# A change to a kernel

A Trainium2 kernel in raw Bass. Each change is traced through the code before it is run; then its result is given, and at the end why.

## The inputs

From the reference program:

~~~python
D_MODEL = 1024
BATCH = 1
SEQ = 1024
DEPTH = 1
EPS = 1e-6
POOL_WINDOWS = (2, 4, 8, 16)
POOL_GROUP = D_MODEL // 8
POOL_WIDTH = len(POOL_WINDOWS) * POOL_GROUP
DIL_PAIRS = ((128, 1), (512, 4), (2048, 16))
DIL_HEADS_PER_GROUP = 4
DIL_HEADS = len(DIL_PAIRS) * DIL_HEADS_PER_GROUP
DIL_HEAD_DIM = 64
DIL_QKV_WIDTH = DIL_HEADS * DIL_HEAD_DIM
DIL_OUT_WIDTH = DIL_HEADS_PER_GROUP * DIL_HEAD_DIM
REL_BUCKETS = 32
REL_MAX_DIST = 2048
SB_HEADS = 4
SB_HEAD_DIM = 128
SB_WIDTH = SB_HEADS * SB_HEAD_DIM
SB_BLOCK = 128
S5_WIDTH = D_MODEL // 2
S5_CH = 16
S5_GROUPS = S5_WIDTH // S5_CH
S5_STATE = 64
FFN_HIDDEN = ((8 * D_MODEL + 3 * 256 - 1) // (3 * 256)) * 256
N_BRANCHES = 4
IN_WIDTH = POOL_WIDTH + 3 * DIL_QKV_WIDTH + 3 * SB_WIDTH + S5_WIDTH
BRANCH_WIDTHS = (POOL_WIDTH, DIL_OUT_WIDTH, SB_WIDTH, S5_WIDTH)
BRANCH_WIDTH = sum(BRANCH_WIDTHS)
DN_HEAD_DIM = 128
DN_WIDTH = D_MODEL // 2
DN_HEADS = DN_WIDTH // DN_HEAD_DIM
SHORT_CONV = 4
GLA_VAL_DIM = 128
def setup_inputs(seed=0):
    out = dict(first_inputs(seed))
    for name, value in second_inputs(seed + 1).items():
        if name != "x":
            out[name + "_2"] = value
    return out
def setup_inputs(seed=0):
    import zlib
    import numpy as np
    out = dict(_drawn_inputs(seed))
    spreads = {}
    factors = {'pool_scale': 3.018,
     's5_a_re': 200.0,
     's5_a_im': 62.72,
     's5_log_dt': 64.0,
     's5_b_re': 64.0,
     's5_b_im': 64.0,
     's5_c_re': 64.0,
     's5_c_im': 64.0,
     'ffn_norm_g': 2.955}
    for name, (base, spread) in spreads.items():
        noise = np.random.default_rng([zlib.crc32(name.encode()), seed]).standard_normal(out[name].shape)
        drawn = base * np.exp(spread * noise) if base else spread * noise
        out[name] = jnp.asarray(drawn.astype(out[name].dtype))
    for name, factor in factors.items():
        out[name] = (out[name] * factor).astype(out[name].dtype)
    return out
~~~

## The kernel

This version passes the check below. Parts that the changes do not touch are left out, as marked.

~~~python
import math
import numpy as np
import concourse.bass as bass
from concourse import mybir
from concourse.alu_op_type import AluOpType as ALU
F32 = mybir.dt.float32
F32R = mybir.dt.float32r
I32 = mybir.dt.int32
ACT = mybir.ActivationFunctionType
AXX = mybir.AxisListType.X
T = 1024
NEG = -1.0e30
EPS = 1e-6
ALPHA = 2.0 ** 0.25
MAGIC = 12582912.0
FFN_CUT = (6, 8, 8)
PLAIN = (2, 3)
DILS = (1, 4, 16)
HN_ = (0, 2, 1, 3)
VCOLS = {}
_at = 0
for _n, _w in (("attn_g", 8), ("ffn_g", 8), ("fin_g", 8), ("ln0_g", 8), ("ln0_b", 8), ("ln1_g", 8), ("ln1_b", 8),
               ("ln2_g", 8), ("ln2_b", 8), ("pool_s", 4), ("s5_d", 4), ("c", 8), ("b_ada", 48), ("conv", 48),
               ("dn_g", 1), ("gla_bg", 2), ("gla_g", 1), ("fconv", 132), ("fconv_b", 44), ("alog", 4), ("dtb", 4),
               ("a_re", 16), ("a_im", 16), ("ldt", 16)):
    VCOLS[_n] = (_at, _w)
    _at += _w
NV = _at
def t5_buckets(dil):
    dist = np.arange(129) * dil
    df = np.maximum(dist, 1).astype(np.float32)
    large = 16 + (np.log(df / np.float32(16)) / np.float32(math.log(2048 / 16)) * np.float32(16)).astype(np.int32)
    large = np.minimum(large, 31)
    return np.where(dist < 16, dist, large)
def shape_constants():
    c = {}
    i = np.arange(128)
    c["ident"] = np.eye(128, dtype=np.float32)
    c["upper"] = (i[:, None] <= i[None, :]).astype(np.float32)
    c["negU"] = -(i[:, None] >= i[None, :]).astype(np.float32)
    c["mS"] = np.where(i[:, None] > i[None, :], 0.0, NEG).astype(np.float32)
    c["mT"] = np.where(i[:, None] <= i[None, :], 0.0, NEG).astype(np.float32)
    lev = np.zeros((7, 128, 128), np.float32)
    for l in range(7):
        s = 1 << l
        lev[l] = ((i[:, None] // s) % 2 == 1) & ((i[None, :] // s) == (i[:, None] // s) - 1)
    c["lev"] = np.concatenate([lev[0]] + [lev[l].T[:, i // (1 << l) % 2 == 1] for l in range(1, 7)], 1)
    c["mG"] = ((i[:, None] <= i[None, :]) & (i[:, None] // 64 == i[None, :] // 64)).astype(np.float32)
    c["scanm"] = np.broadcast_to((np.arange(T) % 64 != 0).astype(np.float32), (128, T))
    c["tpos"] = np.broadcast_to(np.arange(T, dtype=np.float32), (128, T))
    cnt = np.zeros((128, 4, 16), np.float32)
    for g, w in enumerate((2, 4, 8, 16)):
        cnt[:, g, :] = np.float32(1.0) / np.minimum(np.arange(16) + 1, w).astype(np.float32)
    c["cnt"] = cnt.reshape(128, 64)
    hot = np.zeros((32, 3, 384), np.float32)
    pen = np.full((128, 3, 384), NEG, np.float32)
    for g, d in enumerate(DILS):
        b = t5_buckets(d)
        for dist in range(129):
            hot[b[dist], g, dist + 127] = 1.0
            pen[:, g, dist + 127] = 0.0
    c["hot"] = np.concatenate([hot.reshape(32, 1152), np.zeros((96, 1152), np.float32)])
    c["pen"] = pen.reshape(128, 1152)[0:4]
    blk = np.where(i[:, None] // 64 == i[None, :] // 64, 0.0, NEG).astype(np.float32)
    c["blk"] = blk
# ... lines 66 to 72 stand in the diff
PROJ = [("small", 28)]
for _hp in range(2):
    PROJ += [("gq", 16 + _hp), ("gk", 18 + _hp), ("gv", 20 + 2 * _hp), ("gv", 21 + 2 * _hp)]
    _h = 2 * _hp
    PROJ += [("q", _h), ("k", 4 + _h), ("v", 8 + _h)] + [("z", 12 + _h)] * (_hp == 0)
    PROJ += [("gz", 24 + _h), ("gz", 25 + _h)]
    PROJ += [("q", _h + 1), ("k", 5 + _h), ("v", 9 + _h)] + [("z", 12 + _h)] * (_hp == 1) + [("z", 13 + _h)]
def weight_plan():
    plan = []
    def tiles(name, fts, kt, k0=0):
        for ft in fts:
            plan.append((name, ft, k0, kt))
    def merge(b, kt, beside=()):
        for ft in range(9):
            if ft < 8 and (b, ft) not in EARLY:
                plan.append(("w_gate", b * 8 + ft, 0, 8))
            if ft == 1:
                plan.extend(("w_in", x, 0, 8) for x in beside)
            if ft:
                plan.append((f"w_br{b}", ft - 1, 0, kt))
    def ups(name, plain):
        tiles(name, [x for i in range(plain) for x in (i, i + 22)], 8)
        for i in range(plain, 22):
            tiles(name, (i, i + 22), 8)
            plan.extend((name + s, i, 0, 8) for s in ("_s12", "_s34"))
    tiles("w_in", range(34, 38), 8)
    tiles("w_gate", [8 * b + ft for b, ft in EARLY_S5], 8)
    tiles("w_glu", [x for i in range(4) for x in (i, i + 4)], 4)
    merge(3, 4)
    tiles("w_in", range(0, 4), 8)
    merge(0, 4)
    tiles("w_in", [4, 5], 8)
    for g in range(3):
        tiles("w_in", [10 + 2 * g, 11 + 2 * g, 16 + 2 * g, 17 + 2 * g] + ([6 + 2 * g, 7 + 2 * g] if g < 2 else []), 8)
    tiles("w_gate", [8 * b + ft for b, ft in EARLY_DIL], 8)
    merge(1, 2, (22, 26, 30))
    for h in range(1, 4):
        tiles("w_in", [22 + h, 26 + h, 30 + h], 8)
    tiles("w_gate", [8 * b + ft for b, ft in EARLY_SB], 8)
    merge(2, 4)
    tiles("w_out", range(8), 8)
    ups("w_up", PLAIN[0])
    k0 = 0
    for n in FFN_CUT:
        tiles("w_down", range(8), n, k0)
        k0 += n
    tiles("w_down", range(8), n, k0 - n)
    tiles("w_in2", [ft for _, ft in PROJ], 8)
    tiles("w_o", range(8), 8)
    tiles("w_o", range(8), 8)
    ups("w_up2", PLAIN[1])
    k0 = 0
    for n in FFN_CUT:
        tiles("w_down2", range(8), n, k0)
        k0 += n
    return plan
PLAN = weight_plan()
RING = 3
KEPT = len(PLAN) - 5
def place(i):
    return i % RING if i < KEPT else RING + i - KEPT
def is_sums(i):
    return PLAN[i][0].endswith(("_s12", "_s34"))
def last_sums(i):
    for j in range(i + 1, min(i + 4, len(PLAN))):
        if PLAN[j][0].endswith("_s34"):
            return j
def used_part(i):
    if i + 2 < len(PLAN) and PLAN[i + 2][0].endswith("_s34"):
        return slice(4, 8)
    return slice(0, PLAN[i][3])
TB = 4 * T
SHARED = {
    "parts_hi": "xn_hi gx_hi ys5_hi yp_hi yd_hi ysb_hi mx_hi hn_hi f1_hi ln0_hi ox_hi ln1_hi f2_hi",
    "parts_lo": "xn_lo gx_lo ys5_lo yp_lo yd_lo ysb_lo mx_lo hn_lo f1_lo ln0_lo ox_lo ln1_lo f2_lo",
    "pe_sums": "x_ss f1_ss rfin_ss ln0_s ln0_ss ln1_s ln1_ss ln2_s ln2_ss ln2_total gn_ss unit_ss ada_mm bias_mm pool_mm G_mm",
    "pe_turned": "s5_ut s5_wt s5_yt yd_t dil_vT sb_vT abt_t tok kt_t gl_kT",
    "act_roots": "xn_rstd_ln xn_rstd f1_root_ln f1_root rfin_ln rfin ln0_root_ln ln0_root ln1_root_ln ln1_root ln2_root_ln ln2_root "
                 "gn_root_ln gn_root unit_root_ln unit_root",
    "act_squares": "x_sq sq t1_sq ln0_sq ln1_sq ln2_sq ln2_mu_sq gn_sq unit_sq",
# ... lines 153 to 203 left out
    def land(self, kind, *which):
        return self.count(kind, which, 16)
# ... lines 206 to 208 left out
    def then_inc(self, *a):
        return self
# ... lines 211 to 216 left out
    def dma_start(self, *a, **k):
        return self
# ... lines 219 to 245 left out
    def wait_ge(self, kind, *which):
        if (kind, which) == (self.own, (0,)):
            return
        name, value = self.signals.at(kind, which)
        if value > self.past.get(name, 0):
            self.e.wait_ge(self.signals.sems[name], value)
            self.past[name] = value
# ... lines 253 to 258 left out
    def next_product(self, name, ft, k0=0):
# ... lines 260 to 276 left out
def build(nc, A, out, scr, spill, bsc, hid):
    from contextlib import ExitStack
    ctx = ExitStack()
    with ctx:
        sig = Signals(lambda kind: ctx.enter_context(nc.semaphore(kind)))
        give, land = sig.give, sig.land
# ... lines 283 to 341 left out
        def begin_sp(sp, name, ft, k0=0):
# ... lines 343 to 346 left out
        def begin_act(act, name, ft, k0=0):
# ... lines 348 to 351 left out
        def begin_dve(dve, name, ft, k0=0):
# ... lines 353 to 698 left out
        def beside_pe(pe):
            def stream():
                for p, (name, ft) in enumerate(BESIDE):
                    done = ("s5_u", ft - 34) if name == "w_in" else ("gate", ft // 8, ft % 8)
# ... lines 703 to 708 left out
        def beside_act(act, slot):
            for kind, p in slot_events(slot, 6, 2):
# ... lines 711 to 713 left out
                else:
# ... lines 715 to 717 left out
                    else:
# ... lines 719 to 722 left out
                        act.e.activation(g_early, psum.of(BESIDE0 + p), ACT.Sigmoid).then_inc(*give("gate", ft // 8, ft % 8))
# ... lines 724 to 727 left out
        def beside_sp(sp, slot):
            for kind, p in slot_events(slot, 0, 0):
# ... lines 730 to 732 left out
                elif name == "w_gate" and p < len(BESIDE) - 1:
                    sp.wait_ge("gate", ft // 8, ft % 8)
                    sp.e.dma_start(spill[:, 18 + ft, :], g_early).then_inc(*land("gate_out", ft // 8, ft % 8))
# ... lines 736 to 1052 left out
                    for _ in range(2 if i < 8 else 5):
                        yield
                    m = mod[:, 8 * j:8 * j + 8]
                    dve.wait_ge("ada_mm", j)
                    if j in (1, 2, 4, 5):
                        dve.e.tensor_tensor(m, psum.of(f"ada{j}")[:, 0:8], vec("b_ada", 8 * j, 8), ALU.add).then_inc(*dve.step())
                        dve.wait_ge(*dve.last)
                        dve.e.tensor_scalar(m, m, 1.0, None, ALU.add).then_inc(*give("mod", j))
                    else:
                        dve.e.tensor_tensor(m, psum.of(f"ada{j}")[:, 0:8], vec("b_ada", 8 * j, 8), ALU.add).then_inc(*give("mod", j))
        def cond_pe(pe, j0):
            _, ada = COND[j0]
            for i in range(16):
                yield
                j = j0 + i // 8
                if i % 8 == 7:
                    for _ in range(2 if i < 8 else 5):
                        yield
                    ps = psum.take(pe, [3], f"ada{j}", ("mod", j))
                    pe.wait_ge("ada", j0, i)
                    for f in range(8):
                        ins = pe.e.matmul(ps[:, f:f + 1], ada[i // 8][:, f * 128:(f + 1) * 128], ones[:, 0:1], start=True, stop=True)
                    ins.then_inc(*give("ada_mm", j))
        SG = {3: [sgl[0], sgl[1]], 0: None, 1: None, 2: None}
        BEFORE = {0: 3, 1: 0, 2: 1}
        KT = {3: 4, 0: 4, 1: 2, 2: 4}
        def gate_buffer(b, ft):
            if b == 3:
                return g_early if ft == 0 else SG[3][(ft - 1) % 2]
            return SG[b][ft % 2]
        def merge_pe(pe, b, ys, branch=None, beside=iter(())):
            def gate(ft):
                if (b, ft) not in EARLY:
                    product(pe, dense, "w_gate", b * 8 + ft, XN, ("gate", b, ft))
            if b != 3:
                gate(0)
            for ft in range(8):
                if ft < 7:
                    gate(ft + 1)
                if ft == 0 and branch:
                    branch(pe)
                next(beside, None)
                product(pe, dense, f"w_br{b}", ft, ys, ("merged", 3, ft) if b == 3 else ("br", b, ft))
                next(beside, None)
                next(beside, None)
            for _ in beside:
                pass
        def merge_act(act, b, clear, branch=None, done=None):
            def gate(ft):
                if (b, ft) in EARLY:
                    return
                i = begin_act(act, "w_gate", b * 8 + ft)
                act.wait_ge("prod", i)
                if ft - 2 >= (1 if b == 3 else 0):
                    act.wait_ge("merged", b, ft - 2)
                else:
                    act.wait_ge(*clear)
                act.e.activation(gate_buffer(b, ft), psum.of(i), ACT.Sigmoid).then_inc(*give("gate", b, ft))
            if b != 3:
                gate(0)
            for ft in range(8):
                if ft < 7:
                    gate(ft + 1)
                if ft == 0 and branch:
                    branch(act)
                begin_act(act, f"w_br{b}", ft)
                if done:
                    done(act, ft)
        def merge_dve(dve, b, branch=None, beside=iter(()), done=None):
            def gate(ft):
                if (b, ft) not in EARLY:
                    begin_dve(dve, "w_gate", b * 8 + ft)
            if b != 3:
                gate(0)
            for ft in range(8):
                if ft < 7:
                    gate(ft + 1)
                if ft == 0 and branch:
                    branch(dve)
                next(beside, None)
                i = begin_dve(dve, f"w_br{b}", ft)
                g = gate_buffer(b, ft)
                dve.wait_ge("prod", i)
                dve.wait_ge("gate_in" if (b, ft) in EARLY and (b, ft) not in RESIDENT else "gate", b, ft)
                if b == 3:
                    dve.e.tensor_tensor(merged[:, ft, :], psum.of(i), g, ALU.mult).then_inc(*give("merged", b, ft))
                else:
                    dve.e.tensor_tensor(g, psum.of(i), g, ALU.mult).then_inc(*give("br", b, ft))
                    dve.wait_ge("br", b, ft)
                    dve.wait_ge("merged", BEFORE[b], ft)
                    dve.e.tensor_tensor(merged[:, ft, :], merged[:, ft, :], g, ALU.add).then_inc(*give("merged", b, ft))
                next(beside, None)
                next(beside, None)
                if done:
                    done(dve, ft)
            for _ in beside:
                pass
        def merge_sp(sp, b, clear, branch=None, beside=iter(())):
            def gate(ft):
                if (b, ft) not in EARLY:
                    begin_sp(sp, "w_gate", b * 8 + ft)
                elif (b, ft) not in RESIDENT:
                    if ft - 2 >= (1 if b == 3 else 0):
                        sp.wait_ge("merged", b, ft - 2)
                    else:
                        sp.wait_ge(*clear)
                    sp.wait_ge("gate_out", b, ft)
                    sp.e.dma_start(gate_buffer(b, ft), spill[:, 18 + 8 * b + ft, :]).then_inc(*land("gate_in", b, ft))
            if b != 3:
                gate(0)
            for ft in range(8):
                if ft < 7:
                    gate(ft + 1)
                if ft == 0 and branch:
                    branch(sp)
                next(beside, None)
                begin_sp(sp, f"w_br{b}", ft)
                next(beside, None)
                next(beside, None)
            for _ in beside:
                pass
        def early_pe(pe, ring, gates):
            for b, ft in gates:
                yield from product_steps(pe, ring, "w_gate", 8 * b + ft, XN, ("gate", b, ft))
        def early_act(act, gates, into, clear, tables=None):
            for n, (b, ft) in enumerate(gates):
                i = begin_act(act, "w_gate", 8 * b + ft)
                for _ in range(7):
                    yield
                act.wait_ge("prod", i)
                act.wait_ge("gate_out", *gates[n - 1]) if n else act.wait_ge(*clear)
                act.e.activation(into, psum.of(i), ACT.Sigmoid).then_inc(*give("gate", b, ft))
                if tables:
                    act.e.preload_act_table_set(tables)
                yield
        def early_dve(dve, gates):
            for b, ft in gates:
                begin_dve(dve, "w_gate", 8 * b + ft)
                for _ in range(8):
                    yield
        def early_sp(sp, gates, into):
            for b, ft in gates:
                begin_sp(sp, "w_gate", 8 * b + ft)
                for _ in range(8):
                    yield
                if (b, ft) not in RESIDENT:
                    sp.wait_ge("gate", b, ft)
                    sp.e.dma_start(spill[:, 18 + 8 * b + ft, :], into).then_inc(*land("gate_out", b, ft))
        PADW = 16
        cnt = mem("cnt", work_at, [128, 64])
        pw = mem("pw", work_at + 256, [128, 4, 128])
        psets = [[mem("pool", work_at + 2304 + (3 * a + b) * 4160, [128, PADW + T]) for b in range(3)] for a in range(2)]
        pool_top = work_at + 2304 + 6 * 4160
        SG[0] = [tile("sg", pool_top + n * TB) for n in range(2)]
        YPOOL = [(Y[0][:, f, :], Y[1][:, f, :], ("yp_lo", f)) for f in range(4)]
        def window_tiles(g):
            u, s, s2 = psets[g % 2]
            src, dst = u, s
            for _ in range(g + 1):
                src, dst = dst, (s2 if dst is s else s)
            return u, s, s2, src, dst
        def pool_sp(sp):
            sp.wait_ge("merged", 3, 7)
            sp.wait_ge("mod", 1)
            sp.e.dma_start(cnt, A["c_cnt"]).then_inc(*land("c_cnt"))
            sp.e.dma_start(pw, A["pool_w"]).then_inc(*land("c_pw"))
            for g in range(4):
                begin_sp(sp, "w_in", g)
        def pool_pe(pe):
            for g in range(5):
                if g < 4:
                    product(pe, dense, "w_in", g, XN, ("pool_u", g))
                if 1 <= g < 4:
                    pool_mix_pe(pe, g - 1)
        def pool_mix_pe(pe, g):
            dst = window_tiles(g)[4]
            ps = psum.take(pe, dense, f"pmix{g}", ("pool_y", g))
            pe.wait_ge("c_pw")
            pe.wait_ge("pool_m", g, 2)
            for h in range(2):
                ins = pe.e.matmul(ps[:, h * 512:(h + 1) * 512], pw[:, g, :], dst[:, PADW + h * 512:PADW + (h + 1) * 512], start=True, stop=True)
            ins.then_inc(*give("pool_mm", g))
        def pool_act(act):
            act.wait_ge("merged", 3, 7)
            act.wait_ge("mod", 1)
            for g in range(4):
                i = begin_act(act, "w_in", g)
                act.wait_ge("prod", i)
                if g >= 2:
                    act.wait_ge("yp_lo", g - 2)
                act.e.copy(psets[g % 2][0][:, PADW:], psum.of(i)).then_inc(*give("pool_u", g))
# ... lines 1244 to 1311 left out
        def dil_sp(sp):
# ... lines 1313 to 1320 left out
            for g in range(3):
# ... lines 1322 to 1331 left out
                side = queries(g + 1) if g < 2 else early_sp(sp, EARLY_DIL, dil_gate)
# ... lines 1333 to 1344 left out
        def dil_pe(pe):
# ... lines 1346 to 1388 left out
            for g in range(3):
# ... lines 1390 to 1396 left out
                side = queries(side_ring, g + 1) if g < 2 else early_pe(pe, side_ring, EARLY_DIL)
# ... lines 1398 to 1413 left out
        def dil_act(act):
# ... lines 1415 to 1445 left out
            for g in range(3):
# ... lines 1447 to 1455 left out
                side = queries(g + 1) if g < 2 else early_act(act, EARLY_DIL, dil_gate, ("dil_vT", 2, 1))
# ... lines 1457 to 1467 left out
            act.wait_ge("gate_out", *EARLY_DIL[-1])
        def dil_dve(dve):
# ... lines 1470 to 1509 left out
            for g in range(3):
# ... lines 1511 to 1517 left out
                side = queries(g + 1) if g < 2 else early_dve(dve, EARLY_DIL)
# ... lines 1519 to 2380 left out
        def down_half(pe, f, ft, hf, hs, inside=None):
# ... lines 2382 to 2802 left out
        for kind, ft in PROJ:
# ... lines 2804 to 2837 left out
        G_STEPS = ("gate", "sum", "exp", "kd", "kT", "at", "st0", "st1", "o", "sq", "root", "d", "parts")
# ... lines 2839 to 2849 left out
        def gla_pe(pe, hp, step):
# ... lines 2851 to 2881 left out
            if step == "gate":
# ... lines 2883 to 2909 left out
        def gla_act(act, hp, step):
            b, tA, tB = gb_[hp], gA[hp], gB[hp]
            if step == "gate":
# ... lines 2913 to 2931 left out
            elif step == "kT":
                away_landed(act, hp)
                if hp == 0:
                    act.wait_ge("lane2", "spill")
# ... lines 2936 to 2957 left out
        def gla_dve(dve, hp, step):
# ... lines 2959 to 2998 left out
            elif step == "kT":
                away_landed(dve, hp)
                if hp == 0:
                    for k in range(4, 8):
                        dve.wait_ge(f"lane{k}", "spill")
# ... lines 3004 to 3034 left out
        def store_heads(sp, hp):
            for hh in range(2):
                n = 2 * hp + hh
                sp.wait_ge("ox_lo", 4 + n, 0)
                sp.e.dma_start(spill[:, 12 + n, :], GLO[hp][hh].bitcast(F32)).then_inc(*land(f"away{4 + n}", "lo"))
                sp.e.dma_start(spill[:, 22 + n, :], GHI[hp][hh].bitcast(F32)).then_inc(*land(f"away{8 + n}", "hi"))
        def unparked(sp, n):
            x = PARKED[n].rearrange("p a b -> p (a b)") if n >= 4 else PARKED[n]
            sp.e.dma_start(x, spill[:, 16 + n, :]).then_inc(*land(f"lane{n}", "unpark"))
        def proj_sp(sp):
            puts = iter(range(8))
            for slot, (kind, ft) in enumerate(PROJ):
# ... lines 3047 to 3052 left out
                else:
                    for _ in range(PUTS.get(slot, 0)):
                        k = next(puts)
                        sp.wait_ge("put", k)
                        sp.e.dma_start(spill[:, k, :], X2[:, k, :]).then_inc(*land(f"lane{k}", "spill"))
                if kind == "z":
                    sp.wait_ge("z_out", ft)
                    sp.e.dma_start(spill[:, 8 + ft - 12, :], work_tile("z", ft)).then_inc(*land(f"away{ft - 12}", 0))
                if slot == 2:
                    sp.wait_ge("lane3", "spill")
# ... lines 3063 to 3068 left out
                for n in PARK_AT.get(slot, ()):
                    x = PARKED[n].rearrange("p a b -> p (a b)") if n >= 4 else PARKED[n]
                    sp.wait_ge(*PARK_OF[n])
                    sp.e.dma_start(spill[:, 16 + n, :], x).then_inc(*land(f"lane{n}", "park"))
# ... lines 3073 to 3084 left out
        def proj_pe(pe):
# ... lines 3086 to 3122 left out
            for slot, (kind, ft) in enumerate(PROJ):
                gla_steps(pe, gla_pe, slot, ("st1",) if slot > 2 else ("gate",))
                if slot == 2:
# ... lines 3126 to 3129 left out
                    gla_pe(pe, 0, "gate")
# ... lines 3131 to 3238 left out
        def proj_dve(dve):
# ... lines 3240 to 3287 left out
            def token(ft):
                dve.wait_ge("tok", ft)
                if ft < 16:
                    h = ft - 8
                    if h < 2:
                        dve.wait_ge(f"lane{h}", "spill")
# ... lines 3294 to 3477 left out
        def delta_sp(sp):
            for h in range(4):
                sp.wait_ge("rc_o", 3, h)
                sp.e.dma_start(zD[h][:, :, 0:512], spill[:, 8 + h, :].rearrange("p (a b) -> p a b", a=2)).then_inc(*land(f"away{h}", "back"))
            for n in range(4):
                sp.wait_ge("pp_tx", (2, 6)[n // 2], 6)
                sp.wait_ge(f"away{8 + n}", "hi")
                sp.e.dma_start(XH[0][:, 4 + n, :].bitcast(F32), spill[:, 22 + n, :]).then_inc(*land(f"away{8 + n}", "back"))
            for n in range(4):
                sp.wait_ge("pp_tx", (3, 7)[n // 2], 6)
                sp.wait_ge(f"away{4 + n}", "lo")
                sp.e.dma_start(XH[1][:, 4 + n, :].bitcast(F32), spill[:, 12 + n, :]).then_inc(*land(f"away{4 + n}", "back"))
# ... lines 3490 to 3716 left out
        def o_sp(sp):
            for k in range(8):
# ... lines 3719 to 3723 left out
                sp.e.dma_start(X1[:, k, :], spill[:, k, :]).then_inc(*land(f"lane{k}", "back"))
# ... lines 3725 to 4004 left out
def kernel(**inputs):
# ... lines 4006 to 4012 left out
    spill = nc.dram_tensor("spill", (128, 50, T), F32, kind="Internal").ap()
    bsc = nc.dram_tensor("bsc", (4, 3, 384), F32, kind="Internal").ap()
    hid = nc.dram_tensor("hid", (128, 52, T), F32, kind="Internal").ap()
    build(nc, A, out, scr, spill, bsc, hid)
# ... lines 4017 to 4019 left out
~~~

## The check

Each version is built for the chip and then run in the instruction-level simulator with its race detector on. The run must end, and the outputs must be finite and agree with the reference within bounds. A version can fail by a data race, a semaphore race, a deadlock, NaN or inf, wrong values, a read of memory that it has not written, or a refusal by the build. The simulator fills memory that was never written with NaN and refuses most reads of bytes that still belong to an earlier tile. The race detector takes semaphore waits and drains, with what follows from them, as order. Queue order serves between TensorE's matmuls and transposes, except in the row-tile case below; on another engine it does not order a compute instruction's write after an earlier compute instruction's read, whatever the distance. It also counts as data races, when nothing orders them, two engines on one PSUM bank and 32-partition quadrant, reads included; two matmuls from different row tiles of one tiling mode into one bank and quadrant; and two Pool instructions in which different Q7 cores both read or both write the same 16 partitions, the cores being counted from each operand's start partition. A wait on an engine's compute instruction covers its earlier compute instructions. Most reads of SBUF or PSUM bytes last written under another tensor's name are refused, padding included.

## Change 1, to the kernel above

~~~diff
--- before.py
+++ after.py
@@ -66,7 +66,7 @@
     return {k: np.ascontiguousarray(v) for k, v in c.items()}
 CONST_SHAPES = {k: v.shape for k, v in shape_constants().items()}
 EARLY_S5 = ((3, 2), (3, 4), (3, 6), (0, 0), (0, 2), (0, 4), (0, 6), (1, 0), (1, 6), (2, 6), (3, 0))
-EARLY_DIL = ((1, 2), (1, 4))
+EARLY_DIL = ((1, 2), (1, 4), (1, 3))
 EARLY_SB = ((2, 2), (2, 4), (2, 0))
 RESIDENT = ((3, 0), (2, 0))
 EARLY = EARLY_S5 + EARLY_DIL + EARLY_SB
~~~

### Trace

1. The diff has one hunk. `EARLY_DIL` grows from `((1, 2), (1, 4))` to `((1, 2), (1, 4), (1, 3))`. This moves gate product `w_gate` 11 from the merge of branch 1 into the dilated branch. It touches `PLAN`, the side generators at g = 2, `dil_gate`, spill slot 18+8+3 = 29, `gate_buffer(1,3)` = `SG[1][1]`, and the signals `gate`, `gate_out` and `gate_in`.

2. Plan order. `tiles("w_gate", ... EARLY_DIL)` now emits 10, 12, 11, and `merge(1, ...)` skips ft 3 through `(b, ft) not in EARLY`. The length of `PLAN` and `KEPT` are unchanged. The generators `early_pe/act/dve/sp` all walk the same tuple, so they ask for 10, 12, 11 in that order. Agreement with the plan holds.

3. Do the side generators get enough steps? Two gates took 16 resumptions and three take 24. The stepping loops of `dil_*` and any drain after them are left out. The merges drain their `beside` with `for _ in beside: pass`, but the dilated loops cannot be read. This stays open and no failure is charged to it.

4. Spill slot 29. Early gates of branch 0 use 18, 20, 22, 24. Branch 1 uses 26, 28, 30, 32, branch 2 uses 34, 36, 38, 40, and branch 3 uses 44 and up. The tensor has 50 slots. The later printed uses are 0..7, 8..11, 12..15, 16+n with n<6, and 22+n with n<4. No printed line shares 29 while the gate lives there.

5. `dil_gate` reuse. For n = 2, ACT executes `act.wait_ge("gate_out", *gates[n - 1])`, which is gate_out(1,4), before overwriting `into`. SP stores after `wait_ge("gate", 1, 3)`. The closing `act.wait_ge("gate_out", *EARLY_DIL[-1])` now names (1,3), the last store. The stores are therefore one at a time, and `gate_out` stays well ordered.

6. Reload into `SG[1][1]`. The SP gate(3) waits for merged(1,1), so the earlier reader of that buffer has finished. It then waits gate_out(1,3) and issues the DMA. ACT's next write there is ft 5, after merged(1,3). DVE at ft 3 picks `gate_in`, since (1,3) is in `EARLY` and not in `RESIDENT`. The data bytes are ordered.

7. Is the count on `gate_in` still ordered? `Signals(lambda kind: ... nc.semaphore(kind))` makes a semaphore per kind, and `land` does `self.count(kind, which, 16)`. The indices (b, ft) thus only choose a value on one `gate_in` semaphore. `SHARED` as printed can only join kinds.

8. Before the change, branch 1 reloads are ft 0, 2, 4, 6. Reload 2 waits merged(1,0), and DVE produces that only after waiting gate_in(1,0). Reload 4 waits merged(1,2), after gate_in(1,2), and 6 follows likewise. One reload is in flight at a time.

9. After the change, let B be the value before branch 1. Reload 0 lands at B+16. In iteration ft=1, SP waits merged(1,0) and issues reload 2, target B+32. In iteration ft=2, SP waits merged(1,1) and issues reload 3, target B+48. merged(1,1) needs only `gate(1,1)` from ACT and its own branch product. DVE waits gate_in(1,2) in iteration ft=2, after giving merged(1,1). So reload 3 can be issued while reload 2 is still moving.

10. Could something in SP between the two hold it back? Between them stand `begin_sp(sp, "w_br1", 1)` and the `beside` steps. The body of `begin_sp` is left out. No printed line makes SP itself wait on gate_in.

11. Does the SP queue order the two completions? The Trainium skill (DMA: Bandwidth & Descriptors) says completion is not FIFO per issuing engine, and warns that two in-flight DMAs sharing a semaphore let a wait be filled by the later one's increments. DVE's wait for B+32 can be met by reload 3's increments while `SG[1][0]` is still incomplete.

12. The pair 3 and 4 repeats it. Reload 4 waits merged(1,2), which says nothing of gate_in(1,3), so the wait for B+48 can be met by reload 4. Reload 6 waits merged(1,4), past gate_in(1,4), and is serial again.

13. Weighing: step 9 holds on the printed lines and is a wait that different increments can meet. The resulting possible early read of `SG[1][0]` follows from that same fault. The unseen stepping of step 3 is the remaining alternative, as a build refusal or hang. The forecast is a semaphore race on `gate_in` in the merge of branch 1.

Verdict before the run: it fails with a semaphore race (chance of passing: 8 in 100).

### Result

The version failed with a semaphore race.

~~~text
SemaphoreRace: DVE (I-21756) waits for semaphore $209 gate_in >= 144, which can be met by SP (I-26996) (incremented it to 144) and also by SP (I-27005) (incremented it to 160): on hardware the wait may pass after either.
~~~

## Trying a fix

Steps 9 and 11 found this fault. Eleven reloads count 16 each: `gate_in` 144 is (1, 2) from I-26996, and 160 is (1, 3) from I-27005. DVE's wait is I-21756. Step 12 names the second pair, (1, 3) and (1, 4), which needs the same order.

~~~diff
--- before.py
+++ after.py
@@ -1158,4 +1158,6 @@
                         sp.wait_ge(*clear)
                     sp.wait_ge("gate_out", b, ft)
+                    if (b, ft - 1) in EARLY and (b, ft - 1) not in RESIDENT:
+                        sp.wait_ge("gate_in", b, ft - 1)
                     sp.e.dma_start(gate_buffer(b, ft), spill[:, 18 + 8 * b + ft, :]).then_inc(*land("gate_in", b, ft))
             if b != 3:
~~~

SP now issues reload (1, 3) only after (1, 2) has landed, and (1, 4) only after (1, 3), so each later increment follows those that DVE's wait counts. Every awaited DMA is already issued and needs nothing further from SP, so no new cycle arises. Counts and space stay the same. The remaining risk is a second fault in left-out lines, such as another user of spill slot 29 or the third side gate's stepping. Chance of passing: 88 in 100.

The patched version passed the check.

The passing run bears out the cause and cures both pairs; the patched version was not run on a chip. "Eleven reloads count 16 each" is false: `EARLY` has 17 gates and `RESIDENT` takes two, so fifteen reloads count 16 each, and (1, 2) is the ninth. The patch gives up overlap between consecutive reloads in those two pairs. No other printed pair meets its condition, and the moved gate product stays early.

## Why change 1 failed

A wait for at least a count is safe from an increment it did not count if that increment is ordered after the wait or after the increments counted; the DMA skill page warns of two DMAs in flight on one semaphore. Before the change only even gates were early, so the merged(b, ft-2) wait followed DVE's wait for the branch's previous reload. By that page, a chip could read a partly landed `SG[1][0]`; not run.

The trace in hindsight. The forecast was right. Step 9 decided it by finding that merged(1,1) comes before the wait for gate_in(1,2); its B is 112.

Step 9's "needs only `gate(1,1)` from ACT and its own branch product" is false: DVE also waits merged(0,1). Step 4's "branch 2 uses 34, 36, 38, 40" is false: (2,0) is in `RESIDENT`, so 34 is not stored. Step 6's "The data bytes are ordered" is false for reload 3's landing, as step 12 shows with reload 4.

Step 3's "Two gates took 16 resumptions and three take 24" is false for SP: `early_sp` issues the last store after its last `yield`, so that store needs a 17th resumption with two gates and a 25th with three.

Steps 3 and 10 rested partly on left-out lines. The failing result settles that the build accepts the stepping and that nothing unseen orders the two reloads. The patched version passed, so neither the stepping nor slot 29 hid a second fault that the check finds.

To carry over. When a change adds a DMA to a stream that shares one semaphore, check that its increments follow every wait that does not count them, or else the increments which that wait counts. A wait that frees its alternating buffer may cover only the use two turns back.
